# A change to a kernel

A Trainium2 kernel in raw Bass. Each change is traced through the code before it is run; then its result is given, and at the end why.

## The inputs

From the reference program:

~~~python
D_MODEL = 1024
BATCH = 1
SEQ = 512
DEPTH = 2
N_MIXERS = 2
EPS = 1e-6
NEG_INF = -1e30
FORCE_SCORE = 1e9
N_HEADS = 16
HEAD_DIM = 64
N_KV_GROUPS = 4
HEADS_PER_GROUP = N_HEADS // N_KV_GROUPS
ATTN_WIDTH = N_HEADS * HEAD_DIM
KV_WIDTH = N_KV_GROUPS * HEAD_DIM
CMP_BLOCK = 32
CMP_STRIDE = 16
CMP_HIDDEN = 256
SEL_BLOCK = 64
SEL_TOPK = 16
WINDOW = 512
Q_BLOCK = 64
NSA_IN = ATTN_WIDTH + 6 * KV_WIDTH + 3 * N_HEADS + ATTN_WIDTH
SSM_WIDTH = D_MODEL
SSM_GROUP = 16
SSM_GROUPS = SSM_WIDTH // SSM_GROUP
SSM_STATE = 64
SCAN_CHUNK = 128
DT_MIN = 1e-3
DT_MAX = 1e-1
DEPTH_2 = 1
RET_HEADS = 4
RET_DK = 128
RET_DV = 256
RET_CHUNK = 128
GLA_HEADS = 4
GLA_DK = 128
GLA_DV = 256
GLA_RANK = 16
GLA_TAU = 16.0
GLA_LOG_GATE_MIN = -1.0
GLA_CHUNK = 64
SWA_Q_HEADS = 16
SWA_KV_HEADS = 4
SWA_HEAD_DIM = 64
SWA_WINDOW = 128
N_BRANCH = 3
BRANCH_WIDTH = RET_HEADS * RET_DV
D_FF = -(-8 * D_MODEL // (3 * 256)) * 256
NORM_EPS = 1e-6
GN_EPS = 1e-5
D_IN = sum(IN_SPLITS)
def setup_inputs(seed=0):
    out = dict(first_inputs(seed))
    for name, value in second_inputs(seed + 1).items():
        if name != "x":
            out[name + "_2"] = value
    return out
def setup_inputs(seed=0):
    import zlib
    import numpy as np
    out = dict(_drawn_inputs(seed))
    spreads = {}
    factors = {'l0_norm': 4.169,
     'l0_cmp_k_pe': 8.0,
     'l0_cmp_v_pe': 8.0,
     'l1_norm': 5.293,
     'l1_lambda_re': 8.0,
     'l1_b_re': 2.787,
     'l1_b_im': 2.768,
     'l1_c_re': 2.811,
     'l1_c_im': 2.799,
     'ret_norm_b_2': 5.272,
     'attn_sinks_2': 5.125}
    for name, (base, spread) in spreads.items():
        noise = np.random.default_rng([zlib.crc32(name.encode()), seed]).standard_normal(out[name].shape)
        drawn = base * np.exp(spread * noise) if base else spread * noise
        out[name] = __import__('jax').numpy.asarray(drawn.astype(out[name].dtype))
    for name, factor in factors.items():
        out[name] = (out[name] * factor).astype(out[name].dtype)
    return out
~~~

## The kernel

This version passes the check below. Parts that the changes do not touch are left out, as marked.

~~~python
from collections import deque
from contextlib import ExitStack
import numpy as np
import concourse.bass as bass
from concourse import mybir
F32 = mybir.dt.float32
F32R = mybir.dt.float32r
U32 = mybir.dt.uint32
ALU = mybir.AluOpType
ACT = mybir.ActivationFunctionType
AX = mybir.AxisListType.X
S = 512
# ... lines 13 to 23 left out
class Events:
# ... lines 25 to 35 left out
    def up(self, sem, *names):
        return self._step(sem, 1, names)
# ... lines 38 to 42 left out
    def now(self, sem):
        n = self.count.get(sem, 0)
        return (self.handle(sem), n) if n else (None, 0)
    def at(self, *name):
        if self.known is None:
            return None, 0
        sem, n = self.known[name]
        return (self.handle(sem), n) if n else (None, 0)
class Passed:
    def __init__(self, engine):
        self.engine = engine
        self.done = {}
    def wait_ge(self, handle, n):
        if handle is not None and self.done.get(handle, 0) < n:
            self.done[handle] = n
            self.engine.wait_ge(handle, n)
# ... lines 59 to 62 left out
        self.of = {}
        self.before = {}
# ... lines 65 to 67 left out
        self.of[key] = i
# ... lines 69 to 73 left out
class Plan:
# ... lines 75 to 77 left out
        self.tiles = {}
        self.bank = Rota(8)
# ... lines 80 to 98 left out
    def piece(self, name, at, lo, n, split=True):
# ... lines 100 to 103 left out
        self.tiles[key] = (src, K, M)
# ... lines 105 to 123 left out
        at = [self.piece(w, (col,), 0, 1024) for w, col in keys]
# ... lines 125 to 147 left out
        self.tiles[key] = (src, K, 128)
# ... lines 149 to 669 left out
        keys, at = self.leading([("w_fg", 0), ("w_fu", 0)], "h3")
# ... lines 671 to 773 left out
    def gla(self):
# ... lines 775 to 787 left out
        for h in range(4):
# ... lines 789 to 801 left out
            for n in range(7):
                self.bank.take(("gv", h, n))
                self.step("gla_st", h, n)
                self.bank.give(("gv", h, n))
# ... lines 806 to 808 left out
            for i in range(2):
                self.bank.take(("go", h, i))
            self.step("gla_o", h)
            for i in range(2):
                self.bank.give(("go", h, i))
            self.tick(2)
            for e in range(2):
                self.bank.take(("gt", h, e))
            self.step("gla_t", h)
            self.tick()
            for e in range(2):
# ... lines 820 to 822 left out
                self.bank.give(("gt", h, e))
# ... lines 824 to 912 left out
def tensor(c, pe):
    on = Passed(pe)
    up, at, now, bank, before = c.ev.up, c.ev.at, c.ev.now, c.banked, c.before
    plan = c.plan
    PE = "pe_banked"
    def mm(key, i, base, k0, k1, ends):
# ... lines 919 to 924 left out
        for k in range(k0, k1):
            cols = slice((k - base) * M, (k - base + 1) * M)
# ... lines 927 to 935 left out
    def pair(keys, pieces):
        src = plan.tiles[keys[0]][0]
        hi, lo = c.moving[src]
        for k in range(KT):
            cols = slice(k * 128, k * 128 + 128)
# ... lines 941 to 952 left out
    def mm_half(key, i, k0, k1, a):
        src, K, M = plan.tiles[key]
        cut = slice(a * 256, a * 256 + 256)
# ... lines 956 to 961 left out
        for k in range(k0, k1):
            cols = slice((k - k0) * 128, (k - k0) * 128 + 128)
# ... lines 964 to 981 left out
    def lead(keys, pieces, k, a):
        hi, lo = c.moving[plan.tiles[keys[0]][0]]
        cols, cut = slice(k * 128, k * 128 + 128), slice(a * 256, a * 256 + 256)
# ... lines 985 to 1003 left out
    def tok(keys, i, j, n, kper, src):
# ... lines 1005 to 1007 left out
        for t, key in enumerate(keys):
# ... lines 1009 to 1011 left out
            rows = slice(t * 128, t * 128 + 128)
            for kk in range(kper):
                k = j * kper + kk
                cols = slice(kk * n, kk * n + n)
# ... lines 1016 to 1024 left out
    def tok_twin(keys, i, j, src):
# ... lines 1026 to 1028 left out
        for t in range(4):
# ... lines 1030 to 1032 left out
            rows = slice(t * 128, t * 128 + 128)
            for kk in range(4):
                k = j * 4 + kk
                cols = slice(kk * 256, kk * 256 + 256)
# ... lines 1037 to 1063 left out
    def vecs():
        on.wait_ge(*at("ident"))
    def gate_t():
# ... lines 1067 to 1069 left out
        for t in range(4):
            m = pe.transpose(b[:, t * 48:t * 48 + 48], c.gT[:, t * 128:t * 128 + 128], c.ident[0:48, 0:48])
# ... lines 1072 to 1109 left out
    def soft_in(r):
# ... lines 1111 to 1114 left out
        for j in range(4):
            x = pe.transpose(b[:, j * 128:j * 128 + 128], c.pcT[:, r, j * 128:j * 128 + 128], c.ident[:, :])
        x.then_inc(*up(PE, ("cq", r)))
    def cmp_t(r):
# ... lines 1119 to 1121 left out
        for j in range(4):
            x = pe.transpose(b[:, j * 128:j * 128 + 128], c.sC[:, j * 128:j * 128 + 128], c.ident[:, :])
# ... lines 1124 to 1143 left out
    def nc(u):
        t, a, j = plan.units[u]
        for i, part in enumerate(plan.nsa_parts(j)):
            b = bank(("p", u, i))
            on.wait_ge(*before(plan.bank, ("p", u, i)))
            for m, (br, k) in enumerate(part):
                on.wait_ge(*at("pn", u, br))
                x = pe.transpose(b[:, m * 128:m * 128 + 128], c.P(u)[:, br, k * 128:k * 128 + 128], c.ident[:, :])
            x.then_inc(*up(PE, ("p", u, i)))
    def nd(u):
        t, _, j = plan.units[u]
        g2, r = t // 4, t % 4
        q = slice(j * 128, j * 128 + 128)
# ... lines 1157 to 1186 left out
    def prep_wt(b, i, hf):
# ... lines 1188 to 1190 left out
        for q in range(4):
            x = pe.transpose(k[:, q * 128:q * 128 + 128],
                             c.WT[i][:, 4 * hf + q, :, :].rearrange("p k n -> p (k n)"), c.ident[:, :])
        x.then_inc(*up(PE, ("wt", b, i, hf)))
    def rsS():
# ... lines 1196 to 1198 left out
        for t in range(4):
            for a in range(2):
                x = pe.matmul(b[a * 64:a * 64 + 64, t:t + 1], c.rs[:, :].rearrange("p (n s) -> p s n", s=8)[:, 2 * t + a, :],
                              c.ident[:, 0:1], start=True, stop=True)
        x.then_inc(*up(PE, ("rsS",)))
    def rows(b):
        for i in range(2):
# ... lines 1206 to 1208 left out
            for g in range(8):
                x = pe.transpose(u[:, g * 64:g * 64 + 64], c.Z[:, 8 * i + g, :, :].rearrange("p s n -> p (s n)"),
                                 c.ident[0:64, 0:64])
# ... lines 1212 to 1225 left out
    def outputs(b):
        CA, T = c.mCA[b % 2], c.mT[b % 2]
        halves = [slice(0, 64), slice(64, 128)]
# ... lines 1229 to 1232 left out
        for q in range(4):
            cols = slice(q * 128, q * 128 + 128)
            for i in range(2):
                for side in range(2):
                    p, h = q + 4 * i, side ^ i
                    pe.matmul(ys[i][halves[side], cols], c.U[b][:, 2 * p + h, :], T[:, 2 * p + h, :],
                              start=(q == 0), stop=False, skip_group_check=True)
        on.wait_ge(*at("xs", b))
        for q in range(4):
            cols = slice(q * 128, q * 128 + 128)
            for part in range(2):
                for i in range(2):
                    for side in range(2):
                        p, h = q + 4 * i, side ^ i
                        x = pe.matmul(ys[i][halves[side], cols], c.Xs[b % 2][halves[h], part, p, :],
                                      CA[halves[h], part, p, 1:9, :].rearrange("p k n -> p (k n)"),
                                      start=False, stop=(part == 1), skip_group_check=True)
                    if (q, part) == (3, 1):
                        x.then_inc(*up(PE, ("y", b, i)))
    def turned(b):
        for i in range(2):
            y = bank(("yt", b, i))
            on.wait_ge(*before(plan.bank, ("yt", b, i)))
            on.wait_ge(*at("Yo", b, i))
            for k in range(8):
                x = pe.transpose(y[:, k * 64:k * 64 + 64], c.Yo[:, i, k, :, :, :].rearrange("p q h n -> p (q h n)"),
                                 c.ident[0:64, 0:64])
            x.then_inc(*up(PE, ("yt", b, i)))
    def rsT():
        b = bank("rsT")
        on.wait_ge(*before(plan.bank, "rsT"))
        on.wait_ge(*at("rst"))
        for t in range(4):
            x = pe.matmul(b[:, t:t + 1], c.rst[:, t * 128:t * 128 + 128], c.ident[:, 0:1], start=True, stop=True)
        x.then_inc(*up(PE, ("rsT",)))
    def ret_s(u):
        h, kt = u // 4, u % 4
        W = S - 128 * kt
        b = bank(("rs", u))
        on.wait_ge(*before(plan.bank, ("rs", u)))
        on.wait_ge(*at("rq", h))
        on.wait_ge(*at("rk", h))
        pe.matmul(b[:, 0:W], c.rk[:, h, kt * 128:kt * 128 + 128], c.rq[:, h, kt * 128:S], start=True, stop=True).then_inc(
            *up(PE, ("rs", u)))
    def ret_p(u):
        h, kt = u // 4, u % 4
        W = S - 128 * kt
        on.wait_ge(*at("sT", u))
        on.wait_ge(*at("w_rv"))
        for e in range(2):
            if kt == 0:
                on.wait_ge(*before(plan.bank, ("ro", h, e)))
            col = h * 256 + e * 128
            x = pe.matmul(bank(("ro", h, e))[:, kt * 128:S], c.rv[:, kt, col:col + 128], c.sT[u % 3][:, 0:W],
                          start=(kt == 0), stop=(kt == 3))
        x.then_inc(*up(PE, ("rp", u)))
    def head_inv(gen, eps, dst):
        b = bank(("hi", gen))
        on.wait_ge(*before(plan.bank, ("hi", gen)))
        on.wait_ge(*at("hq", gen))
        pe.matmul(b, c.ones[:, :], c.sqb[plan.sqb.of["hq", gen, 0]], start=True, stop=True).then_inc(
            *up(PE, ("hi", gen), ("freed", ("hq", gen, 0))))
    def gla_z(h):
        b = bank(("gz", h))
        on.wait_ge(*before(plan.bank, ("gz", h)))
        on.wait_ge(*at("al"))
        on.wait_ge(*at("ga"))
        pe.matmul(b, c.al[:, h * 128:h * 128 + 128], c.ga[:, :], start=True, stop=True).then_inc(*up(PE, ("gz", h)))
    def gla_kd(h):
        b = bank(("gk", h))
        on.wait_ge(*before(plan.bank, ("gk", h)))
        on.wait_ge(*at("gta", h))
        for t in range(4):
            x = pe.transpose(b[:, t * 128:t * 128 + 128], c.ta[:, t * 128:t * 128 + 128], c.ident[:, :])
        x.then_inc(*up(PE, ("gk", h)))
    def gla_s(h):
        b = bank(("gs", h))
        q, k = c.gq[h % 2], c.gk[h % 2]
        on.wait_ge(*before(plan.bank, ("gs", h)))
        on.wait_ge(*at("gkinv", h))
        for n in range(8):
            p, t = 64 * (n % 2), n // 2
            x = pe.matmul(b[p:p + 64, t * 64:t * 64 + 64], k[:, n * 64:n * 64 + 64], q[:, n * 64:n * 64 + 64],
                          start=True, stop=True)
        x.then_inc(*up(PE, ("gs", h)))
    def gla_st(h, n):
        b = bank(("gv", h, n))
        p, t = 64 * (n % 2), n // 2
        on.wait_ge(*before(plan.bank, ("gv", h, n)))
        on.wait_ge(*at("kd", h))
        on.wait_ge(*at("w_gv"))
        pe.matmul(b[:, 0:256], c.kd[p:p + 64, t, :], c.gv[p:p + 64, t, h * 256:h * 256 + 256], start=True,
                  stop=True).then_inc(*up(PE, ("gv", h, n)))
    def gla_o(h):
        q = c.gq[h % 2]
        halves = [slice(0, 64), slice(64, 128)]
        for i in range(2):
# ... lines 1330 to 1354 stand in the diff
        on.wait_ge(*at("sq", t))
        on.wait_ge(*at("sk", t // 4))
        for jj in range(2):
            b = [bank(("ws", u + a, jj)) for a in range(2)]
            for a in range(2):
                on.wait_ge(*before(plan.bank, ("ws", u + a, jj)))
            for j in (2 * jj, 2 * jj + 1):
                k0, W = c.span[j]
                col = (j % 2) * 256
                x = [pe.matmul(b[a][:, col:col + W], c.wq[halves[a], t, j * 128:j * 128 + 128],
                               c.wk[halves[a], t // 4, k0:k0 + W], start=True, stop=True) for a in range(2)]
            x[1].then_inc(*up(PE, ("ws", u, jj), ("ws", u + 1, jj)))
    def wc(u):
        on.wait_ge(*at("wn", u))
        for i in range(2):
            b = bank(("wp", u, i))
            on.wait_ge(*before(plan.bank, ("wp", u, i)))
            for n, (j, k) in enumerate(c.blocks[4 * i:4 * i + 4]):
                x = pe.transpose(b[:, n * 128:n * 128 + 128], c.Ps[u % 3][:, j, k * 128:k * 128 + 128], c.ident[:, :])
            x.then_inc(*up(PE, ("wp", u, i)))
    def wd(u):
        t = u // 2
        o = bank(("wo", t))
        on.wait_ge(*before(plan.bank, ("wo", t)))
        for i in range(2):
            on.wait_ge(*at("pTs", u, i))
            on.wait_ge(*at("pTs", u + 1, i))
        on.wait_ge(*at("w_sv"))
        for n, (j, k) in enumerate(c.blocks):
            nb, kt = c.span[j][1] // 128, c.span[j][0] // 128 + k
            for a in range(2):
                g = 2 * (t // 4) + a
                x = pe.matmul(o[a * 64:a * 64 + 64, j * 128:j * 128 + 128], c.wv[:, kt, g * 64:g * 64 + 64],
                              c.pTs[(u + a) % 4][:, n, :], start=(k == 0), stop=(k == nb - 1), skip_group_check=True)
        x.then_inc(*up(PE, ("wd", u), ("wd", u + 1)))
    walk(plan, dict(warm=warm, mm=mm, pair=pair, mm_half=mm_half, total_half=total_half, lead=lead, sum_h3=sum_h3, tok=tok, tok_twin=tok_twin, rsS=rsS, rows=rows, total=total, hold=hold, fence=fence, cmp_end=cmp_end,
                    vecs=vecs, gate_t=gate_t, cmp_w1=cmp_w1, cmp_out=cmp_out,
                    cmp_scores=cmp_scores, soft_in=soft_in, cmp_t=cmp_t, na=na, nc=nc, nd=nd, prep_k=prep_k, prep_wt=prep_wt,
                    states=states, outputs=outputs, turned=turned, rsT=rsT, ret_s=ret_s, ret_p=ret_p,
                    head_inv=head_inv, gla_z=gla_z, gla_kd=gla_kd, gla_s=gla_s, gla_st=gla_st, gla_o=gla_o, gla_t=gla_t,
                    ws=ws, wc=wc, wd=wd))
def walk(plan, steps):
    for name, *rest in plan.order:
        if name in steps:
            steps[name](*rest)
def scalar(c, act):
    on = Passed(act)
    up, at, now, bank, before = c.ev.up, c.ev.at, c.ev.now, c.banked, c.before
    plan = c.plan
    DID = "act_did"
    held = [None]
    def copy(o, i, **k):
        return act.activation(o, i, ACT.Copy, **k)
    def table(name):
        if held[0] != name:
            act.preload_act_table_set(name)
            held[0] = name
    def split(i):
        n = plan.pieces[i][3]
        q = plan.ring[i]
        on.wait_ge(*at("raw", i))
        if i in plan.ringbefore:
            on.wait_ge(*at("used", plan.ringbefore[i]))
        if i in plan.own:
            free_after("fence", 5)
        copy(c.whi[q][:, 0:n], c.raw[i % RR][:, 0:n]).then_inc(*up(DID, ("whi", i)))
    def free_after(name, *rest):
        on.wait_ge(*at(name, *rest, "pe_banked"))
        on.wait_ge(*at(name, *rest, "dve_did"))
        on.wait_ge(*at(name, *rest, "pool_did"))
    def fence(n):
        c.ev.stand(("fence", n), DID)
    def cmp_end():
        c.ev.stand(("cmp_end",), DID)
    def square(gen, k, acc, first):
        g = c.square_scale[gen](k)
        on.wait_ge(*at(*c.square_of[gen](k)))
        if first:
            if gen in c.acc_before:
                on.wait_ge(*at("total", c.acc_before[gen]))
# ... lines 1435 to 1447 left out
    def inv_half(gen, a):
# ... lines 1449 to 1454 left out
        on.wait_ge(*now(DID))
        table("exp_and_others")
        act.activation(dst, dst, ACT.Exp, scale=-0.5).then_inc(*up(DID, ("inv", gen, a)))
    def ev_half(gen, key, a):
        k = key[1]
        cut = slice(a * 256, a * 256 + 256)
# ... lines 1461 to 1473 left out
    def inv(gen, eps, scale, dst):
# ... lines 1475 to 1480 left out
        on.wait_ge(*now(DID))
# ... lines 1482 to 1504 left out
    def cmp_hid(i):
# ... lines 1506 to 1509 left out
        on.wait_ge(*now(DID))
# ... lines 1511 to 1524 left out
    def ev_q(key):
        b, t = bank(key), key[1]
        on.wait_ge(*at("tile", key))
        for a in range(2):
            half = slice(a * 64, a * 64 + 64)
            x = copy(c.qs[half, t, a, :], b[half, :], scale=-0.125)
        x.then_inc(*up(DID, ("qhi", t)))
    def ev_ksw(key):
# ... lines 1533 to 1535 left out
        for a in range(2):
            half, other = slice(a * 64, a * 64 + 64), slice(64 - a * 64, 128 - a * 64)
# ... lines 1538 to 1545 left out
    def cmp_scores(t):
        r, g2 = t % 4, t // 4
        for a in range(2):
            rows = slice(32 * (2 * g2 + a), 32 * (2 * g2 + a) + 32)
# ... lines 1550 to 1569 left out
    def prep_b(b):
# ... lines 1571 to 1574 left out
        for i in range(2):
            for h in range(2):
                half = slice(h * 64, h * 64 + 64)
# ... lines 1578 to 1647 left out
    def ev_su(key):
# ... lines 1649 to 1653 left out
        for t in (2 * i, 2 * i + 1):
            for a in range(2):
                half = slice(a * 64, a * 64 + 64)
# ... lines 1657 to 1665 left out
    def outputs(b):
        for i in range(2):
# ... lines 1668 to 1670 left out
            for side in range(2):
                half, h = slice(side * 64, side * 64 + 64), side ^ i
# ... lines 1673 to 1701 left out
    def rst():
# ... lines 1703 to 1706 left out
        on.wait_ge(*now(DID))
# ... lines 1708 to 1718 left out
    def ev_rows(key):
        name, m, t = key
        dst = c.gv
# ... lines 1722 to 1746 left out
    def head_inv(gen, eps, dst):
# ... lines 1748 to 1755 left out
        on.wait_ge(*now(DID))
# ... lines 1757 to 1764 left out
    def gla_z(h):
# ... lines 1766 to 1770 left out
        on.wait_ge(*now(DID))
        act.activation(c.tb[:, :], c.tb[:, :], ACT.Exp, scale=-1.0).then_inc(*up(DID))
        on.wait_ge(*now(DID))
        table("natural_log")
        act.activation(c.tb[:, :], c.tb[:, :], ACT.Ln, bias=c.ones[:, 0:1]).then_inc(*up(DID, ("tb0", h)))
    def gla_free(h):
        on.wait_ge(*at("gk", h))
        on.wait_ge(*at("St", h, 6))
# ... lines 1779 to 1787 left out
    def gla_kd(h):
        on.wait_ge(*at("gk", h))
        if h:
            on.wait_ge(*at("gv", h - 1, 6))
        copy(c.kd[:, :, :].rearrange("p t d -> p (t d)"), bank(("gk", h))).then_inc(
            *up(DID, ("kd", h), ("freed", ("gk", h))))
    def gla_o(h):
        table("natural_log")
        r = c.gst[:, h, :]
        for t in range(4):
            on.wait_ge(*at("go", h, t // 2))
            x = act.activation(c.ghr[:, t, :], bank(("go", h, t // 2))[:, (t % 2) * 256:(t % 2) * 256 + 256], ACT.Square,
                               accum_out=r[:, t:t + 1])
        x.then_inc(*up(DID))
        on.wait_ge(*now(DID))
        act.activation(r, r, ACT.Ln, bias=c.epst[:, 0:1], scale=1.0 / 256).then_inc(*up(DID))
        on.wait_ge(*now(DID))
# ... lines 1805 to 1855 left out
    def split_h3(k, a):
        cut = slice(a * 256, a * 256 + 256)
# ... lines 1858 to 1886 left out
def vector(c, dve):
    on = Passed(dve)
    up, at, now, bank, before = c.ev.up, c.ev.at, c.ev.now, c.banked, c.before
# ... lines 1890 to 1892 left out
    def tt(o, a, b, op, *names):
        on.wait_ge(*now(DID))
        dve.tensor_tensor(o, a, b, op).then_inc(*up(DID, *names))
    def ts(o, a, s1, op, s2=None, op2=None, *names):
        on.wait_ge(*now(DID))
# ... lines 1898 to 1964 left out
    def cmp_out(i):
# ... lines 1966 to 1970 left out
        for a in range(2):
            half = slice(a * 64, a * 64 + 64)
            x = dve.tensor_tensor(c.kcl[half, :, a, :], kc[half, :, :], c.kch[half, :, a, :].bitcast(F32), S_)
        x.then_inc(*up(DID, ("kcl",), ("freed", ("cmp", 0))))
    def ev_q(key):
        b, t = bank(key), key[1]
        on.wait_ge(*at("qhi", t))
        for a in range(2):
            half, other = slice(a * 64, a * 64 + 64), slice(64 - a * 64, 128 - a * 64)
            x = dve.scalar_tensor_tensor(c.qs[other, t, a, :], b[half, :], -0.125, c.qs[half, t, a, :].bitcast(F32), M, S_)
        x.then_inc(*up(DID, ("q", t), ("freed", key)))
    def ev_ksw(key):
# ... lines 1983 to 1985 left out
        for a in range(2):
            half = slice(a * 64, a * 64 + 64)
            x = dve.tensor_tensor(c.kl[half, i, g2, a, :], b[half, :], c.kh[half, i, g2, a, :].bitcast(F32), S_)
        x.then_inc(*up(DID, ("k", n), ("freed", key)))
    def soft_in(r):
# ... lines 1991 to 1996 left out
        on.wait_ge(*now(DID))
        dve.tensor_reduce(c.cs[:, 0, :], s3, axis=AX, op=ALU.max).then_inc(*up(DID))
        tt(s3, s3, c.cs[:, 0, :].unsqueeze(2).broadcast_to([128, 16, 32]), S_, ("sCs", r))
    def soft_out(r):
# ... lines 2001 to 2003 left out
        on.wait_ge(*now(DID))
        dve.tensor_reduce(c.cs[:, 1, :], s3, axis=AX, op=ALU.add).then_inc(*up(DID))
        on.wait_ge(*now(DID))
# ... lines 2007 to 2029 left out
        one = len(plan.score_banks(u)) == 1
# ... lines 2031 to 2082 left out
    def prep(part):
# ... lines 2084 to 2119 left out
        else:
# ... lines 2121 to 2123 left out
            on.wait_ge(*now(DID))
# ... lines 2125 to 2134 left out
    def prep_b(b):
        p8 = slice(8 * b, 8 * b + 8)
# ... lines 2137 to 2145 left out
    def rotated(o, x, w, n, y, i, b, step, *names):
        p8 = slice(8 * b, 8 * b + 8)
# ... lines 2148 to 2155 left out
    def prep_ca(b, i, n):
# ... lines 2157 to 2162 left out
        if (i, n) == (1, 2):
            on.wait_ge(*now(DID))
# ... lines 2165 to 2217 left out
    def states(b):
        R, wre, wim, xt, xs, D0 = c.Rt[:, b], c.wre, c.wim, c.xt, c.Xs[b % 2], c.D0
        p8 = slice(8 * b, 8 * b + 8)
        vr, vi = [bank(("v", b, i)).rearrange("p (q n) -> p q n", q=8) for i in range(2)]
        on.wait_ge(*at("mag8"))
        on.wait_ge(*now(DID))
# ... lines 2224 to 2232 left out
        for x in (wre, wim):
            fl = x[:, :, :].rearrange("p q n -> p (q n)")
            on.wait_ge(*now(DID))
# ... lines 2236 to 2331 left out
    def ret_out(h, e):
# ... lines 2333 to 2340 left out
        on.wait_ge(*now(DID))
# ... lines 2342 to 2346 left out
    def ev_g(key):
        h = key[1] % 4
        if h >= 2 and key[1] < 4:
            on.wait_ge(*at("go", h - 2, 1))
# ... lines 2351 to 2354 left out
    def gla_in():
        dve.memset(c.At[:, :, :], 0.0).then_inc(*up(DID, ("At0",)))
# ... lines 2357 to 2364 left out
    def gla_dec(h):
        q, k = c.gq[h % 2][:, :], c.gk[h % 2][:, :]
        t3 = c.tb[:, :].rearrange("p (n s) -> p n s", s=64)
        on.wait_ge(*now(DID))
# ... lines 2369 to 2377 left out
    def gla_s(h):
        on.wait_ge(*at("gs", h))
        on.wait_ge(*at("tri"))
        if h:
            on.wait_ge(*at("go", h - 1, 1))
        on.wait_ge(*at("At0"))
        dve.copy_predicated(c.At[:, :, :], c.mk[:, :, :].bitcast(U32),
                            bank(("gs", h))[:, 0:256].rearrange("p (t i) -> p t i", t=4)).then_inc(
            *up(DID, ("At", h), ("freed", ("gs", h))))
    def gla_st(h, n):
        b = bank(("gv", h, n))
        on.wait_ge(*at("gv", h, n))
        names = [("St", h, n), ("freed", ("gv", h, n))]
        if n == 0:
            if h:
                on.wait_ge(*at("go", h - 1, 1))
            dve.tensor_copy(c.St[:, 0, :], b[:, 0:256]).then_inc(*up(DID, *names))
        else:
            on.wait_ge(*at("St", h, n - 1))
            on.wait_ge(*at("cd", h))
            dve.scalar_tensor_tensor(c.St[:, n, :], c.St[:, n - 1, :], c.cd[:, n:n + 1], b[:, 0:256], M, A_).then_inc(
                *up(DID, *names))
    def gla_o(h):
        on.wait_ge(*at("gr", h))
        if h:
            on.wait_ge(*at("gt", h - 1, 1))
        for i in range(2):
            r = c.gst[:, h, 2 * i:2 * i + 2].unsqueeze(2).broadcast_to([128, 2, 256])
            dve.tensor_tensor(c.go[:, 2 * i:2 * i + 2, :], bank(("go", h, i)).rearrange("p (t e) -> p t e", t=2), r, M).then_inc(
                *up(DID, ("gon", h, i), ("freed", ("go", h, i))))
    def gla_out(h, e):
        k = 2 * h + e
        on.wait_ge(*at("gt", h, e))
        on.wait_ge(*at("gate", ("w_gg", k)))
        dve.scalar_tensor_tensor(c.of[:, k, :], bank(("gt", h, e)), c.g_gla[:, k:k + 1], c.of[:, k, :], M, M).then_inc(
            *up(DID, ("gx", k), ("freed", ("gt", h, e))))
# ... lines 2414 to 2462 left out
    def wb(u):
# ... lines 2464 to 2466 left out
        on.wait_ge(*now(DID))
# ... lines 2468 to 2479 left out
    def resid_half(gen, k, a):
        Y = c.mg if gen == "o2" else c.fy
        cut = slice(a * 256, a * 256 + 256)
# ... lines 2483 to 2485 left out
    def split_h3(k, a):
        hi, lo = c.moving["h3"]
        cut = slice(a * 256, a * 256 + 256)
# ... lines 2489 to 2520 left out
def gpsimd(c, gp):
    on = Passed(gp)
    up, at, now = c.ev.up, c.ev.at, c.ev.now
# ... lines 2524 to 2535 left out
    def early():
# ... lines 2537 to 2539 left out
        for a in range(2):
            o = 64 - a * 64
            on.wait_ge(*now(DID))
            gp.memset(c.kl[o:o + 64, :, :, a, :].bitcast(F32), 0.0).then_inc(*up(DID, *([("kl0",)] if a else [])))
        gp.memset(c.Bd[:, :, :, :], 0.0).then_inc(*up(DID, ("Bd0",)))
    def nsa_in():
        on.wait_ge(*at("cmp_pe"))
        on.wait_ge(*now(DID))
# ... lines 2548 to 2602 left out
    def rot(o, a0, a1, op, *names):
        on.wait_ge(*now(DID))
# ... lines 2605 to 2629 left out
def sync(c, sp):
    on = Passed(sp)
    land, at = c.ev.land, c.ev.at
    plan, I = c.plan, c.ins
# ... lines 2634 to 2651 left out
    def consts():
        get(c.vecs[:, 0:11, :], I["vecs"], "vecs")
        get(c.valid, I["c_valid"], "valid")
        get(c.ident[:, :], I["c_ident"], "ident")
# ... lines 2656 to 2740 left out
    def send(k, a):
        cut = slice(a * 256, a * 256 + 256)
# ... lines 2743 to 2752 left out
        self.at = at
# ... lines 2754 to 2759 left out
        at = self.at
# ... lines 2761 to 2763 left out
class Core:
# ... lines 2765 to 2774 left out
    def always(self, r):
# ... lines 2776 to 2790 left out
        self.ones, self.ident = r.take("ones", [128, 128]), r.take("ident", [128, 128])
# ... lines 2792 to 2860 left out
        r.at = max(r.at, self.freed_at_attention_end)
# ... lines 2862 to 2870 left out
    def branches(self, r):
        self.Bh, self.Bl = r.take("Bh", [128, 8, S], F32R), r.take("Bl", [128, 8, S], F32R)
        self.mg, self.of = r.take("mg", [128, 8, S]), r.take("of", [128, 8, S])
# ... lines 2874 to 2884 left out
        self.gv = a.take("gv", [128, 4, 1024])
        self.ga, self.al = a.take("ga", [16, S]), a.take("al", [16, 512])
        self.kd = a.take("kd", [128, 4, 128])
        self.St = a.take("St", [128, 7, 256])
        self.At, self.mk = a.take("At", [128, 4, 64]), a.take("mk", [128, 4, 64])
        self.rm = a.take("rm", [128, S])
        self.ta, self.tb, self.tc = [a.take(f"gt{i}", [128, S]) for i in range(3)]
        self.cd = a.take("cd", [128, 8])
        self.go = a.take("go", [128, 4, 256])
# ... lines 2894 to 2925 left out
        one = lambda k: 1.0
# ... lines 2927 to 2939 left out
        at = self.P_AT[u % 8]
# ... lines 2941 to 3009 left out
    at = np.concatenate([[0], np.cumsum([512, 512, 1024, 1024, 512, 512, 1024, 1024, 16, 1024, 256, 256, 3072])])
# ... lines 3011 to 3043 left out
    def tiles(w, M=128):
# ... lines 3045 to 3098 left out
~~~

## The check

Each version is built for the chip and then run in the instruction-level simulator with its race detector on. The run must end, and the outputs must be finite and agree with the reference within bounds. A version can fail by a data race, a semaphore race, a deadlock, NaN or inf, wrong values, a read of memory that it has not written, or a refusal by the build. The simulator fills memory that was never written with NaN and refuses most reads of bytes that still belong to an earlier tile.

## Change 1, to the kernel above

~~~diff
--- before.py
+++ after.py
@@ -1330,25 +1330,37 @@
             on.wait_ge(*before(plan.bank, ("go", h, i)))
         on.wait_ge(*at("At", h))
         o = [bank(("go", h, t // 2))[:, (t % 2) * 256:(t % 2) * 256 + 256] for t in range(4)]
-        for t in range(4):
+        for t in (0, 2, 1, 3):
             for p in range(2):
-                pe.matmul(o[t][halves[p], :], c.At[halves[p], t, :], c.gv[halves[p], t, h * 256:h * 256 + 256],
+                pe.matmul(o[t][halves[p ^ (t // 2)], :], c.At[halves[p], t, :], c.gv[halves[p], t, h * 256:h * 256 + 256],
                           start=(t % 2 == 0), stop=(t == p == 0), skip_group_check=True)
-        for n in range(1, 8):
+        for n in (1, 2, 3, 5, 4, 7, 6):
             t, p = n // 2, n % 2
             on.wait_ge(*at("St", h, n - 1))
-            x = pe.matmul(o[t][halves[p], :], q[:, n * 64:n * 64 + 64], c.St[:, n - 1, :],
+            x = pe.matmul(o[t][halves[p ^ (t // 2)], :], q[:, n * 64:n * 64 + 64], c.St[:, n - 1, :],
                           start=False, stop=True, skip_group_check=True)
-            if n % 4 == 3:
+            if n in (3, 6):
                 x.then_inc(*up(PE, ("go", h, n // 4)))
     def gla_t(h):
+        halves = [slice(0, 64), slice(64, 128)]
         for e in range(2):
-            b = bank(("gt", h, e))
             on.wait_ge(*before(plan.bank, ("gt", h, e)))
-            for t in range(4):
-                on.wait_ge(*at("gon", h, t // 2))
-                x = pe.transpose(b[:, t * 128:t * 128 + 128], c.go[:, t, e * 128:e * 128 + 128], c.ident[:, :])
-            x.then_inc(*up(PE, ("gt", h, e)))
+            on.wait_ge(*at("gon", h, 0))
+            for t in range(2):
+                pe.transpose(bank(("gt", h, e))[:, t * 128:t * 128 + 128], c.go[:, t, e * 128:e * 128 + 128], c.ident[:, :])
+        on.wait_ge(*at("gon", h, 1))
+        for p in range(2):
+            if p:
+                on.wait_ge(*now(PE))
+            for e in range(2):
+                for t in (2, 3):
+                    o = t * 128 + (1 - p) * 64
+                    x = pe.transpose(bank(("gt", h, e))[:, o:o + 64], c.go[halves[p], t, e * 128:e * 128 + 128],
+                                     c.ident[halves[p], halves[p]])
+                if p:
+                    x.then_inc(*up(PE, ("gt", h, e)))
+            if not p:
+                x.then_inc(*up(PE))
     def ws(u):
         t = u // 2
         halves = [slice(0, 64), slice(64, 128)]
~~~

### Trace

1. Hunks in order.
   - `gla_o` first loop: t runs (0, 2, 1, 3), and the output half becomes `halves[p ^ (t // 2)]`. Touches banks ("go", h, 0) and ("go", h, 1), `c.At`, `c.gv`.
   - `gla_o` second loop: n runs (1, 2, 3, 5, 4, 7, 6) with the same half rule. The increments of `PE` sit on n = 3 and n = 6.
   - `gla_t`: t = 0, 1 keep the 128x128 transposes. t = 2, 3 are split into 64-row transposes by p, with an unnamed `up(PE)` and a `now(PE)` wait between the two p rounds. Touches banks ("gt", h, e), `c.go`, `c.ident`.

2. Is the first loop's output half consistent with the second's?
   - t=2, p=0 (chunk 4) goes to partitions 64-127 of go1, columns 0-255. t=2, p=1 (chunk 5) goes to 0-63. t=3 does likewise in columns 256-511.
   - In the second loop n=5 gives t=2, p=1, half 0. n=4 gives half 1. n=7 gives t=3, half 0, and n=6 gives half 1.
   - Each chunk's state term lands on its own score term. Bank go0 has t//2 = 0 and is unchanged in place.

3. Does a `start` clear bits that a live sum needs?
   - t=0, p=0 clears go0 quadrants 0-1, and p=1 clears quadrants 2-3. t=2, p=0 clears go1 quadrants 2-3, and p=1 clears quadrants 0-1.
   - All four starts come before t=1 and t=3, which have `start=False` and find clear bits in columns 256-511, so they overwrite. No `start` follows in those quadrants.
   - Then n=1..7 find set bits and add. Chunk 0 alone has no state term and keeps `stop=(t == p == 0)`. The accumulation holds.

4. Can two row tiles write one bank x quadrant together?
   - Row tile 0 writes go0 partitions 0-63 and go1 partitions 64-127. Row tile 1 writes go0 64-127 and go1 0-63.
   - That holds for both t of each bank, so no bank x quadrant ever receives both row tiles. The Trainium skill's PSUM page ties the measured collision to one bank x quadrant and found different quadrants of one bank clean for pairs of different engines. Its tiling quotation is stricter, speaking of different row tiles on one bank.
   - The old `gla_o` already sent row tile 0 to half 0 and row tile 1 to half 1 of one bank. `outputs` uses the crossed form, `c.Xs[...][halves[h]]` into `ys[i][halves[side]]` with `h = side ^ i`. Those passing lines run under the same check and settle what it accepts.
   - The second loop has K=128, spanning both row tiles. Consecutive outputs alternate halves: 1, 0, 1, 0, 1, 0, 1. Column tiles may share a bank on disjoint partitions.

5. Are the events of `gla_o` still true?
   - ("go", h, 0) is on n=3; go0's n=1, 2, 3 all come before it. ("go", h, 1) is on n=6, where 6 // 4 = 1, and n=5, 4, 7 come before it. The TensorE page states that matmuls complete in program order.
   - The waits for ("St", h, n-1) ask 0, 1, 2, 4, 3, 6, 5. The vector queue makes St in order, each waiting for its predecessor, so St 4 implies St 3 and St 6 implies St 5. Nothing that makes St waits for go of this h.
   - The vector `gla_s` and `gla_st` of h+1 wait for ("go", h, 1), after every read of `c.At` and `c.St`.

6. Do the readers of the go banks notice the row swap?
   - Scalar `gla_o` squares each row and sums along the free axis into `r[:, t:t + 1]`, a per-partition figure.
   - Vector `gla_o` multiplies the same partition of the bank by `c.gst` of that partition. The visible Ln is also elementwise. Lines 1805 onward are left out, so the rest of that step cannot be read.
   - `c.go[:, t, :]` for t = 2, 3 therefore holds normalised rows with halves exchanged.

7. Does `gla_t` undo it?
   - p=0, t=2: input rows 0-63 hold chunk 5. Output column o = 256 + 64 = 320, which is tokens 320-383, chunk 5.
   - p=1, t=2: rows 64-127 hold chunk 4, at o = 256. For t=3, p=0: chunk 7 at 448. For p=1: chunk 6 at 384.
   - Columns 256-511 are covered exactly once for each e, and t = 0, 1 cover 0-255. Token order is restored for `gla_out`.

8. Are the half transposes legal?
   - Input is [64, 128], identity `c.ident[halves[p], halves[p]]` is the [64, 64] diagonal block, output is [128, 64]. Both SBUF operands start at partition 0 or 64 together.
   - `gate_t` uses the same shape rule with 48 rows, and `gla_st` already runs K=64, M=128 from partition 64. The 64 fp32 columns stay inside a 2 KiB bank.

9. Here both row tiles do write the same bank x quadrants: p=0 and p=1 each write all 128 partitions of gt0 and gt1. Is anything between them?
   - p=0 issues e=0 t=2, 3, then e=1 t=2, 3. After both e, `x.then_inc(*up(PE))` marks the last.
   - p=1 begins with `on.wait_ge(*now(PE))`, whose count includes that increment, so `Passed` cannot skip it. Completion in order covers all four p=0 transposes.
   - The t = 0, 1 transposes use all 128 rows and share array rows with the row-0 tile after them. `outputs` likewise follows K=128 matmuls with 64-row ones in the same banks. The two row tiles are closed off by the wait.

10. Could the moved waits deadlock?
   - PE now waits for `before` of gt1 before finishing gt0. The plan takes both gt banks before `self.step("gla_t", h)`, so gt1's previous holder is not gt0 of this h and was given back earlier. If it is a go bank, its freeing event is vector `gla_o`, which does not need gt of this h.
   - The unnamed increment is on PE itself and already issued when `now(PE)` is awaited. No cycle.

11. Are the reads of `c.go` and the gt events right?
   - t = 0, 1 are read after ("gon", h, 0), and t = 2, 3 after ("gon", h, 1).
   - ("gt", h, 0) is placed after e=0's p=1 pair, and ("gt", h, 1) after the last transpose. Vector `gla_o` of h+1 waits for ("gt", h, 1) before overwriting `c.go`.
   - The extra increment raises `pe_banked` by one per h, four in all. Named events record counts through the same `up`, so later waits shift with it. Only PE steps increment that semaphore in the printed lines.

12. No fault follows from the printed lines. The riskiest new access is the pair of row tiles writing the same gt bank and quadrants, closed by `on.wait_ge(*now(PE))`. Second is the crossed half in go1, undone by `o = t * 128 + (1 - p) * 64`. The forecast is a pass, with some doubt left for the unprinted lines of scalar `gla_o`.

Verdict before the run: it passes the check (chance of passing: 90 in 100).

### Result

The version passed the check. It also gave the right result on a Trainium2 chip.

## Why change 1 passed

A near version failed with a data race:

~~~text
PsumBankConflict: PSUM bank conflict (core 0): PE WRITE(bank5) and the earlier PE WRITE(bank5) both use PSUM bank 5, partitions 0-31, and nothing orders them: the earlier instruction is PE instruction #4778 and engine PE is only synchronized with PE instructions through #4749. PSUM collision: two Tensor Engine matmuls from different row tiles (stationary operands at SBUF partitions 0 and 64, tiling mode 64x128) write the same PSUM bank quadrant (partitions 0-127 and 0-127) without ordering. The PE array runs different row tiles of one tiling mode concurrently; on trn2 this is NRT error 1004 (PSUM_COLLISION) at 4 or more fp32 columns per matmul and silently wrong sums at 1-2 columns.
[cut]
~~~

From that version to this one:

~~~diff
--- before.py
+++ after.py
@@ -1350,11 +1350,16 @@
                 pe.transpose(bank(("gt", h, e))[:, t * 128:t * 128 + 128], c.go[:, t, e * 128:e * 128 + 128], c.ident[:, :])
         on.wait_ge(*at("gon", h, 1))
-        for e in range(2):
-            for t in (2, 3):
-                for p in range(2):
+        for p in range(2):
+            if p:
+                on.wait_ge(*now(PE))
+            for e in range(2):
+                for t in (2, 3):
                     o = t * 128 + (1 - p) * 64
                     x = pe.transpose(bank(("gt", h, e))[:, o:o + 64], c.go[halves[p], t, e * 128:e * 128 + 128],
                                      c.ident[halves[p], halves[p]])
-            x.then_inc(*up(PE, ("gt", h, e)))
+                if p:
+                    x.then_inc(*up(PE, ("gt", h, e)))
+            if not p:
+                x.then_inc(*up(PE))
     def ws(u):
         t = u // 2
~~~

In `gla_t` the blocks t = 2, 3 are transposed by 64-row halves. For p = 0 and p = 1 the input starts at partition 0 and 64, yet both write partitions 0-127 of the same ("gt", h, e) bank. Disjoint columns do not help. By the message, unordered writes from different row tiles of one tiling mode to one bank quadrant collide, and the Trainium skill's PSUM page measured the same.

The line that keeps them apart is `on.wait_ge(*now(PE))`. It runs after all four p = 0 transposes (2 e × 2 t), whose last carries `x.then_inc(*up(PE))`.

The near version had `for p in range(2):` innermost, with no wait between p = 0 and p = 1. Its message names partitions 0 and 64, mode 64x128 and outputs 0-127 for both. The pair is likely two such transposes: the row-split products in `gla_o` write only 64 partitions each, and `gla_st`, the same shape, is unchanged.

In `gla_o`, `halves[p ^ (t // 2)]` gives each row tile its own half in each bank, and `o = t * 128 + (1 - p) * 64` restores token order.

The trace in hindsight. The forecast was right, and step 9 decided it: both row tiles write all partitions of both gt banks, and the awaited count includes the increment after the fourth p = 0 transpose. The recount agrees: output halves 1, 0, 1, 0, 1, 0, 1; St indices 0, 1, 2, 4, 3, 6, 5; half-block columns 320, 256, 448, 384.

Step 4 left a doubt: the quoted tiling guide bars different row tiles from one bank, while the message speaks of a bank quadrant. The two differ in width. The check accepts the crossed halves in `gla_o`, and the chip run gave the right result with them. Step 6 rested on left-out lines of scalar `gla_o`; the pass shows that they tolerate the row swap.

To carry over. When a TensorE operation is split along its input partitions, check which bank quadrants each row tile writes; where two row tiles of one tiling mode share one, look for a completion wait or an explicit drain between them, since disjoint columns do not suffice.
